# A change to a kernel

A Trainium2 kernel in raw Bass. Each change is traced through the code before it is run; then its result is given, and at the end why.

## The inputs

From the reference program:

~~~python
D_MODEL = 2048
BATCH = 1
SEQ = 256
DEPTH = 1
D_MIX = D_MODEL
D_RWKV = D_MIX // 2
RWKV_HEAD = 64
RWKV_HEADS = D_RWKV // RWKV_HEAD
D_POOL = D_MIX - D_RWKV
POOL_WINDOWS = (2, 4, 8, 16)
N_POOL_GROUPS = len(POOL_WINDOWS)
POOL_GROUP = D_POOL // N_POOL_GROUPS
DECAY_LORA = max(32, int(round(1.8 * D_RWKV ** 0.5 / 32)) * 32)
AAA_LORA = max(32, int(round(1.8 * D_RWKV ** 0.5 / 32)) * 32)
GATE_LORA = max(32, int(round(0.6 * D_RWKV ** 0.8 / 32)) * 32)
RWKV_SPLITS = (D_RWKV, 2 * D_RWKV, 3 * D_RWKV, 3 * D_RWKV + DECAY_LORA, 3 * D_RWKV + DECAY_LORA + AAA_LORA)
N_RWKV_COLS = 3 * D_RWKV + DECAY_LORA + AAA_LORA + GATE_LORA
D_IN = N_RWKV_COLS + D_POOL
D_FF = ((8 * D_MODEL // 3 + 255) // 256) * 256
CONV_WIDTH = 3
N_MOD = 6
RMS_EPS = 1e-6
GN_EPS = 64e-5
L2_EPS = 1e-12
D_CONV = D_MODEL // 2
N_HEADS = 16
N_KV_HEADS = 4
HEAD_DIM = 64
D_ATTN = N_HEADS * HEAD_DIM
D_KV = N_KV_HEADS * HEAD_DIM
WINDOW = 128
BLOCK = 128
ROPE_THETA = 10000.0
EPS = 1e-6
def setup_inputs(seed=0):
    out = dict(first_inputs(seed))
    for name, value in second_inputs(seed + 1).items():
        if name != "x":
            out[name + "_2"] = value
    return out
def setup_inputs(seed=0):
    import zlib
    import numpy as np
    out = dict(_drawn_inputs(seed))
    spreads = {}
    factors = {'a0': 3.887,
     'ln_x_w': 3.633,
     'ln_x_b': 8.0,
     'pool_b': 8.0,
     'conv_b': 7.147,
     'norm_mix_g_2': 2.962,
     'b_gate_2': 8.0,
     'sink_logits_2': 64.0,
     'norm_ffn_g_2': 14.03,
     'ffn_conv_b_2': 13.757,
     'norm_final_g_2': 7.875}
    for name, (base, spread) in spreads.items():
        noise = np.random.default_rng([zlib.crc32(name.encode()), seed]).standard_normal(out[name].shape)
        drawn = base * np.exp(spread * noise) if base else spread * noise
        out[name] = jnp.asarray(drawn.astype(out[name].dtype))
    for name, factor in factors.items():
        out[name] = (out[name] * factor).astype(out[name].dtype)
    return out
~~~

## The kernel

This version passes the check below. Parts that the changes do not touch are left out, as marked.

~~~python
from contextlib import ExitStack
import concourse.bass as bass
from concourse import mybir
ALU = mybir.AluOpType
ACT = mybir.ActivationFunctionType
AX = mybir.AxisListType
F32 = mybir.dt.float32
F32R = mybir.dt.float32r
P = 128
T = 256
DM = 2048
KT = DM // P
HEAD = 64
# ... lines 14 to 20 left out
CH = 64
CHUNK = 2048
HALF = CHUNK // 2
RING = 4
DKT = 15
# ... lines 26 to 77 left out
for _name, _ in PHASES:
# ... lines 79 to 123 left out
def blocks_program(nc, stream, x_in, param_in, lora_in, pool_w_in, pool_inv_in, res_in, wkv_in, att_in, out):
    with ExitStack() as ctx:
        def sb(name, shape, dt=F32):
            return ctx.enter_context(nc.sbuf_tensor(name, shape, dt))
        def sem(name):
            return ctx.enter_context(nc.semaphore(name))
# ... lines 130 to 146 left out
        wssq = sb("wssq", [P, T])
# ... lines 148 to 153 left out
        def layout(at=0):
            top = [at]
# ... lines 156 to 169 left out
        rec = layout()
        mix = rec("mix", [P, KT, T])
        g_sb = rec("g_sb", [P, NR, T])
        aa = rec("aa", [P, NR, T])
        kraw = rec("kraw", [P, 2, T])
        rraw = rec("rraw", [P, 2, T])
        vraw = rec("vraw", [P, 2, T])
        ar = rec("ar", [P, 2, 4, 2, CH])
        bk = rec("bk", [P, 2, 2, T])
        nb = rec("nb", [P, 8, 4, CH])
        tinv = rec("tinv", [P, 8, CH])
        tinvt = rec("tinvt", [P, 8, CH])
        zmat = rec("zmat", [P, 8, CH])
        tok = rec("tok", [P, 4, 3, P])
        bm = rec("bm", [P, 2, 8, CH])
# ... lines 185 to 191 stand in the diff
        t2 = rec("t2", [P, 2, T])
        dc = rec("dc", [P, 2, 4])
        cw = rec("cw", [P, N_CWKV])
        kk, bv, t1 = yb[:, 0:2], yb[:, 2:4], ft[:, :]
        lora_w = layout(places["nb"])("lora_w", [P, 3, DR])
        lora_x = layout(places["tok"])("lora_x", [P, 3, T])
        pool_w = layout(places["aa"])("pool_w", [P, NPOOL, 2, 2, P])
# ... lines 199 to 214 left out
        ident = res[:, 0:128]
        ones = res[:, 128:256]
        headones = res[:, 256:384]
# ... lines 218 to 224 left out
        bank = [ctx.enter_context(nc.psum_tensor(f"bank{n}", [P, 512], F32)) for n in range(8)]
        aux, ada = bank[2], bank[3]
        work = bank[4:8]
        raw_full = [sem(f"raw_full{n}") for n in range(RING)]
        x_loaded, par_loaded, res_loaded = sem("x_loaded"), sem("par_loaded"), sem("res_loaded")
        lora_loaded, wkv_loaded = sem("lora_loaded"), sem("wkv_loaded")
        pool_loaded, att_loaded = sem("pool_loaded"), sem("att_loaded")
        out_stored = sem("out_stored")
        hi_ready, lo_ready, half_used, tile_sum = sem("hi_ready"), sem("lo_ready"), sem("half_used"), sem("tile_sum")
        token_shifted, tapped, opened, gate_ready = sem("token_shifted"), sem("tapped"), sem("opened"), sem("gate_ready")
        ada_used, ada_copied, ada_turned, mod_ready = sem("ada_used"), sem("ada_copied"), sem("ada_turned"), sem("mod_ready")
        crep_ready, derived = sem("crep_ready"), sem("derived")
        sq_ready, ssq_ready, stat_ready, std_ready = sem("sq_ready"), sem("ssq_ready"), sem("stat_ready"), sem("std_ready")
        normed, ahi_ready, a_ready = sem("normed"), sem("ahi_ready"), sem("a_ready")
        xnew = sem("xnew")
        scaled, gated, silu_ready = sem("scaled"), sem("gated"), sem("silu_ready")
        ffhi_ready, ff_ready = sem("ffhi_ready"), sem("ff_ready")
        dve_chain, pool_chain = sem("dve_chain"), sem("pool_chain")
        second_mean, second_std = sem("second_mean"), sem("second_std")
        pe_held, pool_held = sem("pe_held"), sem("pool_held")
        lora_act, lora_mm, lora_out = sem("lora_act"), sem("lora_mm"), sem("lora_out")
        cumulated, decays, kk_sq, kk_sum, kk_norm = sem("cumulated"), sem("decays"), sem("kk_sq"), sem("kk_sum"), sem("kk_norm")
        bonus_in, bonus_sum, bonus_added, prep_done = sem("bonus_in"), sem("bonus_sum"), sem("bonus_added"), sem("prep_done")
# ... lines 248 to 254 stand in the diff
        pool_z, pool_mm, pool_out = sem("pool_z"), sem("pool_mm"), sem("pool_out")
        rot_mm, roped, vt_mm, vt_ready = sem("rot_mm"), sem("roped"), sem("vt_mm"), sem("vt_ready")
        score_mm, masked, shifted, expd, divided = sem("score_mm"), sem("masked"), sem("shifted"), sem("expd"), sem("divided")
        av_mm, av_ready = sem("av_mm"), sem("av_ready")
        kk_half, kk_raw, normed_y, convolved = sem("kk_half"), sem("kk_raw"), sem("normed_y"), sem("convolved")
        yahi_ready, ya_ready, merged = sem("yahi_ready"), sem("ya_ready"), sem("merged")
        pt_mm, pt_ready, o_mm, oahi_ready, oa_ready = sem("pt_mm"), sem("pt_ready"), sem("o_mm"), sem("oahi_ready"), sem("oa_ready")
# ... lines 262 to 274 left out
        def pcol(name, n, count=1):
            return par[:, bass.ds(PCOL[name] + n, count)] if not isinstance(n, int) else par[:, PCOL[name] + n:PCOL[name] + n + count]
        def one(t, n):
            if isinstance(n, int):
                return t[:, n]
            return t[:, bass.ds(n, 1)].rearrange("p o n -> p (o n)")
        def col(t, n):
            return t[:, n:n + 1] if isinstance(n, int) else t[:, bass.ds(n, 1)]
        def flat(t):
            return t.rearrange("p a b -> p (a b)")
        def kept(t, n):
            return t[:, n:n + 2] if isinstance(n, int) else t[:, bass.ds(n, 2)]
# ... lines 287 to 290 left out
        def make_chain(eng, counter):
            now = {"n": 0, "i": 0, "per": 0, "due": 0}
            def link(ins):
                now["n"] += 1
                ins.then_inc(counter, 1)
                eng.wait_ge(counter, now["n"] + now["per"] * now["i"])
# ... lines 297 to 309 left out
        def _(sp):
            sp.dma_start(par[:], param_in).then_inc(par_loaded, 16)
            sp.dma_start(res[:], res_in).then_inc(res_loaded, 16)
            def load(r):
                static, i, per = r
                four = static - PLACE[FIRST_CHUNK["wout"]]
                if 0 <= four < 4:
                    first, kt = RAW[FIRST_CHUNK["wout"]], WOUT_ORDER[4 * four]
                    src = stream[first:first + 4, :, kt * P:(kt + 4) * P].rearrange("j p n -> p j n")
                    dst = raw[:, static % RING].rearrange("p (j k) n -> p j (k n)", j=4)
                    sp.dma_start(dst, src).then_inc(raw_full[static % RING], 16)
                    return
                dst = raw[:, static % RING].rearrange("p k n -> p (k n)")
                if isinstance(i, int):
                    src = stream[source(static + per * i)]
                else:
                    src = stream[bass.ds(per * i + source(static), 1)].rearrange("o p n -> p (o n)")
                sp.dma_start(dst, src).then_inc(raw_full[static % RING], 16)
# ... lines 328 to 360 left out
        def _(pe):
# ... lines 362 to 397 left out
            def ada_chunk(r, n):
# ... lines 399 to 402 left out
                src = raw[:, r % RING].rearrange("p k n -> p (k n)")
# ... lines 404 to 441 left out
            def lora_gate(j):
                pe.wait_ge(lora_out, 12 if j < 2 else 16)
                for p in range(2):
                    d = (2 * j + p) * P
                    dst = work[j % 4][:, p * T:(p + 1) * T]
# ... lines 447 to 450 left out
            def hold(signal, value):
                pe.wait_ge(signal, value)
                pe.sem_inc(pe_held, 1)
            def products_step(g):
                hold(prep_done, g + 1)
                for m in range(8):
                    q, p, hh = m // 4, m // 2 % 2, m % 2
                    rows = slice(64 * q, 64 * q + 64)
                    for e in range(2):
                        c = 2 * hh + e
                        for w in range(2):
                            dst = work[m // 2][64 * e:64 * e + 64, (m % 2) * 256 + w * 128:(m % 2) * 256 + w * 128 + 128]
                            mm = nc.tensor.matmul(dst, bk[rows, p, w, c * CH:(c + 1) * CH],
                                                  ar[rows, p, c].rearrange("p a t -> p (a t)"), start=True, stop=True,
                                                  tile_position=(64 * q, 64 * e))
                    if m % 2 == 1:
                        mm.then_inc(products, 1)
            def turn_step(g):
                pe.wait_ge(products_masked, 4 * g + 4)
                hold(token_shifted, LORA_CHUNKS + 6 + 6 * g)
                for n in range(12):
                    ph, w = n // 3, n % 3
                    p, hh = ph // 2, ph % 2
                    cols = slice(hh * P, hh * P + P)
                    src = vraw[:, p, cols] if w == 2 else bk[:, p, w, cols]
                    mm = nc.tensor.transpose(work[n // 4][:, (n % 4) * P:(n % 4 + 1) * P], src, ident)
                    if n % 4 == 3:
                        mm.then_inc(turned, 1)
            def pairs():
                for m in range(8):
                    for e in range(2):
                        yield m, slice(64 * e, 64 * e + 64), (64 * e, 64 * e)
            def z_step(g, level):
                hold(level_ready, 6 * g + level + 1)
                if level == 0:
                    for m, e, at in pairs():
                        mm = nc.tensor.matmul(work[3][e, m * CH:(m + 1) * CH], bm[e, 0, m], eye[e, :], start=True,
                                              stop=True, tile_position=at)
                else:
                    hold(level_done, 6 * g + level)
                    if level == 1:
                        hold(tok_ready, 3 * g + 3)
                    for m, e, at in pairs():
                        mm = nc.tensor.matmul(work[0][e, m * CH:(m + 1) * CH], bm[e, level % 2, m], tinvt[e, m], start=True,
                                              stop=True, tile_position=at)
                mm.then_inc(level_z, 1)
            def t_step(g, level):
                hold(level_zs, 5 * g + level)
                if level < 5:
                    for m, e, at in pairs():
                        mm = nc.tensor.matmul(work[2][e, m * CH:(m + 1) * CH], tinv[e, m], zmat[e, m], start=True,
                                              stop=True, tile_position=at)
                    mm.then_inc(level_t, 1)
                for m, e, at in pairs():
                    mm = nc.tensor.matmul(work[1][e, m * CH:(m + 1) * CH], zmat[e, m], tinv[e, m], start=True, stop=True,
                                          tile_position=at)
                mm.then_inc(level_t, 1)
            def rows_of(c):
                hh, e = c // 2, c % 2
                return 64 * e, [(4 * q + 2 * p + hh, p, q, 2 * p + hh) for p in range(2) for q in range(2)]
            def av_step(g):
                hold(level_done, 6 * g + 1)
                for c in range(4):
                    e, heads = rows_of(c)
                    for m, p, q, ph in heads:
                        at = ((c // 2) * 4 + 2 * p + q) * CH
                        mm = nc.tensor.matmul(work[3][e:e + 64, at:at + CH], nb[e:e + 64, m, 2],
                                              tok[e:e + 64, ph, 2, 64 * q:64 * q + 64], start=True, stop=True,
# ... lines 519 to 569 stand in the diff
            def mean_step(g):
                pe.wait_ge(y_ready, g + 1)
                if g == NGROUP - 1:
                    pe.wait_ge(mod_ready, 6)
                else:
                    pe.wait_ge(kk_norm, g + 2)
                head_sum(t2).then_inc(mean_sum, 1)
# ... lines 577 to 584 left out
                pe.wait_ge(bonus_in, i + 1)
                if i:
                    pe.wait_ge(gn_std, i)
                head_sum(t1).then_inc(bonus_sum, 1)
            def recurrence_step(n, g):
                first = {0: (products_step, ()), 1: (z_step, (0,)), 2: (t_step, (1,)), 3: (t_step, (2,)),
                         4: (t_step, (3,)), 5: (t_step, (4,)), 6: (t_step, (5,)), 7: (u_step, (0,)),
# ... lines 592 to 598 stand in the diff
                    if n in steps:
                        step, more = steps[n]
                        step(g, *more)
                    if part == 0 and n in between:
                        between[n](g)
                    if (n, part) in states:
                        s_step(g, states[n, part])
                        y_step(g, states[n, part])
                    if (n, part) == (12, 0):
                        y_step(g, 3)
                    yield part
# ... lines 610 to 753 left out
            with pe.Fori(0, 4) as i:
                for n in range(8):
# ... lines 756 to 758 left out
                    pair = ya2 if n % 2 == 0 else oa2
# ... lines 760 to 767 left out
        def _(act):
# ... lines 769 to 784 left out
            def fill_hi(fill, shift):
# ... lines 786 to 788 left out
                with act.Fori(0, 4) as i:
                    for q in range(4):
                        act.wait_ge(normed, 16 * (f if f == 0 else f - 1 if f < 4 else f - 2) + q + 1 + 4 * i)
                        if shift is None:
                            nc.scalar.activation(one(ahi, 4 * i + q), yb[:, q], ACT.Copy).then_inc(ahi_ready, 1)
# ... lines 794 to 813 left out
            def copy_ada(n):
# ... lines 815 to 817 left out
                nc.scalar.activation(ada_row[:], ada[:, :], ACT.Copy).then_inc(ada_copied, 1)
# ... lines 819 to 835 left out
            def lora_decay(j):
                act.wait_ge(lora_mm, j + 1)
                for w, (dst, bias) in enumerate(((mix, "w0"), (aa, "a0"))):
                    for p in range(2):
                        nc.scalar.activation(dst[:, 2 * j + p], work[2 * (j % 2) + w][:, p * T:(p + 1) * T], ACT.Sigmoid,
                                             bias=pcol(bias, 2 * j + p)).then_inc(lora_out, 1)
            def shifted_tile(s, m):
# ... lines 843 to 846 left out
                dst = (kraw, rraw, vraw)[m // 2][:, m % 2]
# ... lines 848 to 852 left out
                nc.scalar.activation(dst, joined[:, t % 2], ACT.Identity, scale=col(om_mu, 3 + 8 * (m // 2) + m % 2 + 2 * s))\
                    .then_inc(scaled, 1)
            def turned_out(g):
                for b in range(3):
                    act.wait_ge(turned, 3 * g + b + 1)
                    nc.scalar.activation(tok[:].rearrange("p a b c -> p (a b c)")[:, 512 * b:512 * b + 512], work[b][:, :], ACT.Copy)\
                        .then_inc(tok_ready, 1)
            def keys_out(g):
                act.wait_ge(av_mm, g + 1)
                nc.scalar.activation(av[:].rearrange("p a h t -> p (a h t)"), work[3][:, :], ACT.Copy).then_inc(av_ready, 1)
            def variance_in(g):
                act.wait_ge(centred, g + 1)
                nc.scalar.activation(flat(zmat[:]), flat(t2[:]), ACT.Square).then_inc(var_in, 1)
            def group_std(g):
                act.wait_ge(var_sum, g + 1)
                nc.scalar.activation(flat(zmat[:]), aux[:, :], ACT.Sqrt, bias=gn_eps, scale=1.0 / HEAD).then_inc(gn_std, 1)
            def group_affine(g):
                act.wait_ge(gn_out, 1 + g)
                for p in range(2):
# ... lines 872 to 885 left out
            def high_parts(s, n):
                h = half_started(s, n)
                if h is None or (h % 2 and s and s < SEGMENTS - 1):
# ... lines 889 to 898 left out
            def mixed_high(first, count):
                nc.scalar.activation(ahi[:, first:first + count], mix[:, first:first + count], ACT.Copy).then_inc(ahi_ready, count)
            def segment(s):
                g, last = s - 1, s == SEGMENTS - 1
                for n in range(17):
# ... lines 904 to 906 left out
                    if m is not None:
# ... lines 908 to 917 left out
                    if n == 2 and not last:
                        decay_out(s)
                    if n == (7 if s else 5) and not last:
                        square_keys(s)
                    if n == (8 if s else 6) and not last:
                        key_norm(s)
                    if last and n == 1:
                        act.dma_start(pool_w[:].rearrange("p g a b n -> p (g a b n)"), pool_w_in).then_inc(pool_loaded, 16)
                        act.dma_start(flat(pool_inv[:]), pool_inv_in).then_inc(pool_loaded, 16)
                    if s and n == 12:
                        variance_in(g)
                        if last:
                            act.wait_ge(half_used, READ_BEFORE["mixed"])
                            act.wait_ge(mixed, NGROUP - 1)
                            mixed_high(0, 4)
                    if s and n == 13:
                        group_std(g)
                    if s and n == 14:
# ... lines 936 to 958 left out
            def residual_square(phase, name, j, i):
                act.wait_ge(tile_sum, FIRST_TILE[phase] + j + 1 + 4 * i)
                s = SUMS.index(name)
                if j < 2 and isinstance(i, int) and i == 0:
# ... lines 963 to 968 left out
            def up(phase, conv, bias, tap, which):
# ... lines 970 to 976 left out
                def high(p, i):
                    act.wait_ge(gated, which * NF + p + 1 + 2 * i)
                    nc.scalar.activation(one(ffhi, p + 2 * i), ft[:, p], ACT.Copy).then_inc(ffhi_ready, 1)
# ... lines 980 to 1017 left out
            nc.scalar.activation(wssq[:], wssq[:], ACT.Sqrt, bias=rms_eps, scale=1.0 / DM).then_inc(second_std, 1)
# ... lines 1019 to 1021 left out
            with act.Fori(0, 2) as i:
                for n in range(24):
                    lead("cvb", n, i, 12)
                    if n % 6 == 5:
                        act.wait_ge(opened, n // 6 + 1 + 4 * i)
                        nc.scalar.activation(one(yahi, n // 6 + 4 * i), ft[:, (n // 6) % 2], ACT.Copy).then_inc(yahi_ready, 1)
            act.wait_ge(vt_mm, 1)
            nc.scalar.activation(flat(vtok[:]), work[1][:, :], ACT.Copy).then_inc(vt_ready, 1)
            def attend(n, i, kv):
# ... lines 1031 to 1039 left out
                if n == 4:
                    for e in range(2):
# ... lines 1042 to 1045 left out
                        nc.scalar.activation(flat(pt[:, 2 * e:2 * e + 2]), work[1 + e][:, :], ACT.Copy).then_inc(pt_ready, 1)
                if n == 6:
                    act.wait_ge(o_mm, j + 1)
                    nc.scalar.activation(one(oahi, j), work[3][:, 0:T], ACT.Copy).then_inc(oahi_ready, 1)
# ... lines 1050 to 1064 left out
            with act.Fori(0, 4) as i:
                for n in range(8):
                    lead("ao", n, i, 4)
                    if n % 2 == 1:
                        act.wait_ge(merged, n // 2 + 1 + 4 * i)
                        nc.scalar.activation(one(ahi, n // 2 + 4 * i), ft[:, (n // 2) % 2], ACT.Copy).then_inc(ahi_ready, 1)
# ... lines 1071 to 1077 left out
        def _(dve):
# ... lines 1079 to 1090 left out
            def join(dst, phase, j, i=0, per=0):
                dve.wait_ge(half_used, 2 * FIRST_CHUNK[phase] + (j + 1) * HALVES[phase] + HALVES[phase] * per * i)
                halves = tile_bank(FIRST_TILE[phase] + j).rearrange("p (h t) -> p t h", h=2)
                nc.vector.tensor_reduce(dst, halves, AX.X, ALU.add).then_inc(tile_sum, 1)
# ... lines 1095 to 1123 left out
            nc.vector.tensor_scalar(om_mu[:], pcol("mu", 0, 27), -1.0, 1.0, ALU.mult, ALU.add).then_inc(derived, 1)
            nc.vector.tensor_scalar(om_ka[:], pcol("k_a", 0, NR), -1.0, 1.0, ALU.mult, ALU.add).then_inc(derived, 1)
            nc.vector.tensor_tensor(pbs[:], pcol("pool_b", 0, NR), pcol("pool_scale", 0, NR), ALU.mult).then_inc(derived, 1)
            dve.wait_ge(derived, 3)
            def mod_columns(n):
                dve.wait_ge(ada_turned, n + 1)
                src = aux[:, :].rearrange("p (b g r) -> p g b r", b=4, g=4)[:, :, :, 0]
                dst = mod[:, n].rearrange("p (g b) -> p g b", g=4)
                bias = pcol("b_ada", KT * n, KT).rearrange("p (g b) -> p g b", g=4)
                nc.vector.tensor_tensor(dst, src, bias, ALU.add).then_inc(mod_ready, 1)
# ... lines 1134 to 1144 left out
            def token_shift(dst, t, mu):
                nc.vector.scalar_tensor_tensor(out=dst[:, 1:T], in0=joined[:, t % 2, 0:T - 1], scalar=mu, in1=dst[:, 1:T],
                                               op0=ALU.mult, op1=ALU.add).then_inc(token_shifted, 1)
# ... lines 1148 to 1153 left out
            def preparation(n, i):
                late = 1 if i else 0
                if n == 1:
# ... lines 1157 to 1159 left out
                    for p in range(2):
                        ins = nc.vector.tensor_tensor_scan(en[:, p], scanmask, one(mix, p + 2 * i), 0.0, ALU.mult, ALU.add)
# ... lines 1162 to 1190 left out
                if n == 14:
                    chunks = "p a (c t) -> p (a c) t"
                    arv = ar[:].rearrange("p a c w t -> p (a c) w t")
# ... lines 1194 to 1196 left out
                    nc.vector.tensor_copy(dc[:].rearrange("p a c -> p (a c)"), ep[:].rearrange(chunks, c=4)[:, :, CH - 1])\
# ... lines 1198 to 1202 left out
            def masked_products(g):
                for b in range(4):
                    dve.wait_ge(products, 4 * g + b + 1)
                    nc.vector.tensor_tensor(nb[:, 2 * b:2 * b + 2].rearrange("p m w t -> p m (w t)"),
                                            work[b][:, :].rearrange("p (m x) -> p m x", m=2),
                                            prodmask.unsqueeze(1).to_broadcast([P, 2, 256]), ALU.mult).then_inc(products_masked, 1)
            eyes = eye.unsqueeze(1).to_broadcast([P, 8, CH])
            def mats(b):
                return b[:, :].rearrange("p (m t) -> p m t", m=8)
            def level_start(g):
                dve.wait_ge(level_ready, 6 * g + 1)
                link(nc.vector.tensor_tensor(tinv[:], bm[:, 0], eyes, ALU.add))
                dve.wait_ge(level_z, 6 * g + 1)
                nc.vector.tensor_tensor(tinvt[:], mats(work[3]), eyes, ALU.add).then_inc(level_done, 1)
# ... lines 1217 to 1219 left out
            def level_add(g, level):
                dve.wait_ge(level_t, 9 * g + 2 * level - 1)
                if level < 5:
                    nc.vector.tensor_tensor(tinvt[:], tinvt[:], mats(work[2]), ALU.add).then_inc(level_done, 1)
                    dve.wait_ge(level_t, 9 * g + 2 * level)
                    link(nc.vector.tensor_tensor(tinv[:], tinv[:], mats(work[1]), ALU.add))
                else:
# ... lines 1227 to 1235 stand in the diff
                e = 64 * (c % 2)
                dve.wait_ge(u_mm, 4 * g + c + 1)
                nc.vector.tensor_copy(us[e:e + 64].rearrange("p h t -> p (h t)"), work[1][e:e + 64, 0:256]).then_inc(u_ready, 1)
# ... lines 1239 to 1247 stand in the diff
            def centre(g):
                dve.wait_ge(mean_sum, g + 1)
                nc.vector.scalar_tensor_tensor(out=flat(t2[:]), in0=aux[:, :], scalar=-1.0 / HEAD, in1=flat(t2[:]), op0=ALU.mult,
                                               op1=ALU.add).then_inc(centred, 1)
            def normalise(g):
                dve.wait_ge(gn_std, g + 1)
                link(nc.vector.reciprocal(zmat[:], zmat[:]))
                nc.vector.tensor_tensor(flat(t2[:]), flat(t2[:]), flat(zmat[:]), ALU.mult).then_inc(gn_out, 1)
            def finish_group(g):
                dve.wait_ge(normed_y, 2 * g + 2)
                link(nc.vector.tensor_tensor(t2[:], t2[:], bv, ALU.add))
                nc.vector.tensor_tensor(kept(mix, 2 * g), t2[:], kept(g_sb, 2 * g), ALU.mult).then_inc(mixed, 1)
            def recurrence(n, g):
                if n == 0:
                    masked_products(g)
                if n == 1:
                    level_start(g)
                    level_copy(g, 1)
                if 2 <= n <= 6:
# ... lines 1267 to 1282 stand in the diff
                    s_out(g, 2)
                if n == 11:
                    r_out(g, 3)
                    u_out(g, 3)
                if n == 12:
                    y_out(g)
                    centre(g)
# ... lines 1290 to 1293 left out
            def joined_tile(s, m):
# ... lines 1295 to 1299 left out
                nc.vector.tensor_reduce(mix[:, NR + pooled] if kept_whole else joined[:, t % 2], halves, AX.X, ALU.add)\
# ... lines 1301 to 1307 left out
            def segment(s):
                last = s == SEGMENTS - 1
                for n in range(17):
                    h = half_started(s, n) if n < 16 else None
                    if h is not None:
                        cut_lo(2 * FIRST_CHUNK["wkv"] + wkv_half(s, h) + 2)
                    m = tile_at(s, n)
                    if m is not None:
                        joined_tile(s, m)
                    if n == 16:
                        if m is not None:
# ... lines 1319 to 1326 left out
                    if m is not None:
# ... lines 1328 to 1337 left out
            def mixed_low(first, count, at):
                dve.wait_ge(ahi_ready, 16 * FILLS.index("mixed") + at + count)
# ... lines 1340 to 1350 left out
            def residual_tile(phase, j, i, scale):
                t = FIRST_TILE[phase] + j
                dst = one(x, j + 4 * i)
                def add(half):
# ... lines 1355 to 1359 left out
                add(large_half(t)).then_inc(tile_sum, 1)
# ... lines 1361 to 1375 left out
            def up(phase, conv, taps, which):
# ... lines 1377 to 1383 left out
                def taps_of(j, i):
                    dve.wait_ge(scaled, SCALED[phase] + j + 1 + 4 * i)
                    for m, (tap, back) in enumerate(taps):
                        dst, src = (slice(back, T), slice(0, T - back)) if back > 0 else (slice(0, T + back), slice(-back, T))
                        ins = nc.vector.scalar_tensor_tensor(out=yb[:, j, dst], in0=joined[:, j % 2, src],
# ... lines 1389 to 1392 left out
                    ins.then_inc(tapped, 1)
# ... lines 1394 to 1441 left out
            nc.vector.tensor_tensor(wssq[:], wssq[:], rstd[:], ALU.mult).then_inc(second_mean, 1)
# ... lines 1443 to 1451 left out
            with dve.Fori(0, 2) as i:
                enter(i, 0, 12)
                for n in range(24):
# ... lines 1455 to 1460 left out
                    if n % 6 == 3:
# ... lines 1462 to 1466 left out
                        nc.vector.scalar_tensor_tensor(out=yb[:, 2, 0:T - 1], in0=yb[:, 1, 1:T], scalar=pcol("conv_a_w", cvj + 2),
                                                       in1=yb[:, 2, 0:T - 1], op0=ALU.mult, op1=ALU.add).then_inc(convolved, 1)
# ... lines 1469 to 1475 left out
            def rope(dst, src, turned_bank):
                link(nc.vector.tensor_tensor(turned_rot, turned_bank, sin, ALU.mult))
                link(nc.vector.tensor_tensor(dst, src, cos, ALU.mult))
                nc.vector.tensor_tensor(dst, dst, turned_rot, ALU.add).then_inc(roped, 1)
# ... lines 1480 to 1487 left out
            def attend(n, i, kv):
# ... lines 1489 to 1495 left out
                if n == 1:
                    for e in range(2):
# ... lines 1498 to 1500 left out
                        nc.vector.scalar_tensor_tensor(out=flat(prob[:, e]), in0=work[1 + e][:, :], scalar=HEAD ** -0.5, in1=band,
                                                       op0=ALU.mult, op1=ALU.add).then_inc(masked, 1)
# ... lines 1503 to 1509 left out
                if n == 3:
# ... lines 1511 to 1513 left out
                    for m in range(4):
                        ins = nc.vector.tensor_scalar(prob[:, m // 2, m % 2], prob[:, m // 2, m % 2], small[:, 12 + m:13 + m], None,
# ... lines 1516 to 1518 left out
                    ins.then_inc(divided, 1)
# ... lines 1520 to 1537 left out
            with dve.Fori(0, 4) as i:
                enter(i, 0, 8)
                for n in range(8):
# ... lines 1541 to 1543 left out
                    part = (n // 2) % 2
                    join(yb[:, 2 * part + n % 2], "ao", n, i, 8)
                    dve.wait_ge(tile_sum, t + 1 + 8 * i)
                    link(nc.vector.tensor_tensor(yb[:, 2 * part + n % 2], yb[:, 2 * part + n % 2], one(gates, ct + KT * (n % 2)),
                                                 ALU.mult))
                    if n % 2 == 1:
                        nc.vector.tensor_tensor(ft[:, part], yb[:, 2 * part], yb[:, 2 * part + 1], ALU.add).then_inc(merged, 1)
                        dve.wait_ge(ahi_ready, 16 * FILLS.index("gmix") + n // 2 + 1 + 4 * i)
                        nc.vector.tensor_tensor(one(alo, ct), ft[:, part], one(ahi, ct).bitcast(F32), ALU.subtract).then_inc(a_ready, 1)
# ... lines 1553 to 1561 left out
        def _(pool):
            link, enter, leave = make_chain(pool, pool_chain)
            def sum_squares(name):
# ... lines 1565 to 1567 left out
                if name == "x2":
                    link(nc.gpsimd.memset(wssq[:], 0.0))
                nc.gpsimd.memset(ssq[:], 0.0).then_inc(ssq_ready, 1)
                with pool.Fori(0, 8) as i:
                    enter(i, 0, 2 if name == "x2" else 0)
                    for q in range(2):
                        pool.wait_ge(sq_ready, 16 * s + q + 1 + 2 * i)
                        if name == "x2":
                            link(nc.gpsimd.tensor_tensor(wssq[:], wssq[:], yb[:, q], ALU.add))
                        pool.wait_ge(ssq_ready, 17 * s + q + 1 + 2 * i)
                        nc.gpsimd.tensor_tensor(ssq[:], ssq[:], ft[:, q], ALU.add).then_inc(ssq_ready, 1)
# ... lines 1579 to 1588 stand in the diff
                        pool.wait_ge(level_z, 6 * g + level - 1)
                        pool.wait_ge(level_done, 6 * g + level - 1)
                    mask = cw[:, 256 + CH * level:256 + CH * (level + 1)].unsqueeze(1).to_broadcast([P, 8, CH])
                    nc.gpsimd.tensor_tensor(bm[:, level % 2], nb[:, :, 0], mask, ALU.mult).then_inc(level_ready, 1)
            levels(0)
            with pool.Fori(1, NGROUP) as i:
                levels(i)
# ... lines 1596 to 1598 left out
            for j in range(NPOOL):
# ... lines 1600 to 1603 left out
                src, dst = pad_a, pad_b
                for level in range(j + 1):
                    step = 1 << level
                    link(nc.gpsimd.tensor_tensor(dst[:, :, 16:16 + T], src[:, :, 16:16 + T], src[:, :, 16 - step:16 + T - step], ALU.add))
                    src, dst = dst, src
                link(nc.gpsimd.tensor_tensor(dst[:, :, 16:16 + T], src[:, :, 16:16 + T],
                                             pool_inv[:, j].unsqueeze(1).to_broadcast([P, 2, T]), ALU.mult))
                nc.gpsimd.tensor_tensor(u, dst[:, :, 16:16 + T], u, ALU.subtract).then_inc(pool_z, 1)
# ... lines 1612 to 1624 left out
def _down_chunks(w):
# ... lines 1626 to 1629 left out
    for c in range(3):
        part = t[:, :, DKT * c:DKT * c + DKT]
        m = part.shape[2]
        out[:, c, :, 0:min(m, 8)] = part[:, :, 0:8]
        out[:, c, :, 8:8 + m - 8] = part[:, :, 8:m]
# ... lines 1635 to 1661 left out
def kernel(**inputs):
# ... lines 1663 to 1675 left out
    cols = np.concatenate([np.arange(64 * h, 64 * h + 64) for h in order])
# ... lines 1677 to 1692 left out
    at = 0
# ... lines 1694 to 1740 left out
~~~

## The check

Each version is built for the chip and then run in the instruction-level simulator with its race detector on. The run must end, and the outputs must be finite and agree with the reference within bounds. A version can fail by a data race, a semaphore race, a deadlock, NaN or inf, wrong values, a read of memory that it has not written, or a refusal by the build. The simulator fills memory that was never written with NaN and refuses most reads of bytes that still belong to an earlier tile. The race detector takes semaphore waits and drains, with what follows from them, as order. Queue order serves between TensorE's matmuls and transposes, except in the row-tile case below; on another engine it does not order a compute instruction's write after an earlier compute instruction's read, whatever the distance. It also counts as data races, when nothing orders them, two engines on one PSUM bank and 32-partition quadrant, reads included; two matmuls from different row tiles of one tiling mode into one bank and quadrant; and two Pool instructions in which different Q7 cores both read or both write the same 16 partitions, the cores being counted from each operand's start partition. A wait on an engine's compute instruction covers its earlier compute instructions. Most reads of SBUF or PSUM bytes last written under another tensor's name are refused, padding included.

## Change 1, to the kernel above

~~~diff
--- before.py
+++ after.py
@@ -185,7 +185,8 @@
         rs = rec("rs", [P, 4, CH])
         us = rec("us", [P, 4, CH])
         av = rec("av", [P, 2, 4, CH])
-        state = rec("state", [P, 2, 2, P])
+        state = rec("state", [P, 2, 2, HEAD])
+        faded = rec("faded", [P, 2, HEAD])
         ep = rec("ep", [P, 2, T])
         ea = rec("ea", [P, 2, T])
         en = rec("en", [P, 2, T])
@@ -248,7 +249,7 @@
         products, products_masked, turned, tok_ready = sem("products"), sem("products_masked"), sem("turned"), sem("tok_ready")
         level_ready, level_z, level_zs, level_t, level_done = (
             sem("level_ready"), sem("level_z"), sem("level_zs"), sem("level_t"), sem("level_done"))
-        state_zero, r_mm, r_ready, u_mm, u_ready = sem("state_zero"), sem("r_mm"), sem("r_ready"), sem("u_mm"), sem("u_ready")
+        r_mm, r_ready, u_mm, u_ready = sem("r_mm"), sem("r_ready"), sem("u_mm"), sem("u_ready")
         s_mm, s_ready, y_mm, y_ready = sem("s_mm"), sem("s_ready"), sem("y_mm"), sem("y_ready")
         mean_sum, centred, var_in, var_sum, gn_std, gn_out, mixed = (
             sem("mean_sum"), sem("centred"), sem("var_in"), sem("var_sum"), sem("gn_std"), sem("gn_out"), sem("mixed"))
@@ -519,51 +520,55 @@
                                               tile_position=(e, e))
                 mm.then_inc(av_mm, 1)
             def r_step(g, c):
-                if c == 0:
-                    hold(state_zero, g + 1)
-                    hold(level_done, 6 * g + 6)
-                else:
-                    hold(s_ready, 3 * g + c)
-                e, _ = rows_of(c)
-                for p in range(2):
-                    mm = nc.tensor.matmul(work[0][e:e + 64, p * P:(p + 1) * P], ar[:, p, c, 0], state[:, c % 2, p],
-                                          start=True, stop=True, tile_position=(0, e))
-                mm.then_inc(r_mm, 1)
-            def u_step(g, c):
-                hold(r_ready, 4 * g + c + 1)
+                hold(s_ready, 3 * g + c)
                 e, heads = rows_of(c)
                 for m, p, q, ph in heads:
                     at = (2 * p + q) * CH
-                    mm = nc.tensor.matmul(work[1][e:e + 64, at:at + CH], tinv[e:e + 64, m], rs[e:e + 64, 2 * p + q],
+                    rows = slice(64 * q, 64 * q + 64)
+                    mm = nc.tensor.matmul(work[0][e:e + 64, at:at + CH], ar[rows, p, c, 0], state[rows, c % 2, p],
+                                          start=True, stop=True, tile_position=(64 * q, e))
+                mm.then_inc(r_mm, 1)
+            def u_step(g, c):
+                e, heads = rows_of(c)
+                if c == 0:
+                    hold(level_done, 6 * g + 6)
+                    hold(av_ready, g + 1)
+                else:
+                    hold(r_ready, 3 * g + c)
+                for m, p, q, ph in heads:
+                    at = (2 * p + q) * CH
+                    src = av[e:e + 64, 0, 2 * p + q] if c == 0 else rs[e:e + 64, 2 * p + q]
+                    mm = nc.tensor.matmul(work[1][e:e + 64, at:at + CH], tinv[e:e + 64, m], src,
                                           start=True, stop=True, tile_position=(e, e))
                 mm.then_inc(u_mm, 1)
             def s_step(g, c):
                 hold(u_ready, 4 * g + c + 1)
-                e, _ = rows_of(c)
-                for p in range(2):
-                    dst = work[2][:, p * P:(p + 1) * P]
-                    ph = 2 * p + c // 2
-                    nc.tensor.matmul(dst, tok[e:e + 64, ph, 1], tok[e:e + 64, ph, 2], start=True, stop=False,
-                                     tile_position=(e, 0))
-                    nc.tensor.matmul(dst, tok[e:e + 64, ph, 0], us[e:e + 64, 2 * p:2 * p + 2].rearrange("p h t -> p (h t)"),
-                                     start=False, stop=False, tile_position=(e, 0))
-                    mm = nc.tensor.matmul(dst, ident, state[:, c % 2, p], start=False, stop=True, tile_position=(0, 0))
+                e, heads = rows_of(c)
+                for keys, values, pair in ((1, None, 0), (0, us, 0), (1, None, 1), (0, us, 1)):
+                    for m, p, q, ph in heads[2 * pair:2 * pair + 2]:
+                        cols = slice(64 * q, 64 * q + 64)
+                        rhs = tok[e:e + 64, ph, 2, cols] if values is None else values[e:e + 64, 2 * p + q]
+                        mm = nc.tensor.matmul(work[2][cols, p * HEAD:(p + 1) * HEAD], tok[e:e + 64, ph, keys, cols], rhs,
+                                              start=values is None, stop=values is not None, tile_position=(e, 64 * q))
                 mm.then_inc(s_mm, 1)
             def y_step(g, c):
                 hold(u_ready, 4 * g + c + 1)
                 if c == 0:
                     hold(av_ready, g + 1)
                 e, heads = rows_of(c)
-                for m, p, q, ph in heads:
-                    cols = slice(p * T + c * CH, p * T + (c + 1) * CH)
-                    if q == 0:
-                        nc.tensor.matmul(work[3][:, cols], state[:, c % 2, p], ar[:, p, c, 1], start=True, stop=False,
-                                         tile_position=(0, 0))
-                    dst = work[3][64 * q:64 * q + 64, cols]
-                    nc.tensor.matmul(dst, tok[e:e + 64, ph, 2, 64 * q:64 * q + 64], nb[e:e + 64, m, 3], start=False,
-                                     stop=False, tile_position=(e, 64 * q))
-                    mm = nc.tensor.matmul(dst, us[e:e + 64, 2 * p + q], nb[e:e + 64, m, 1], start=False, stop=True,
-                                          tile_position=(e, 64 * q))
+                for pair, part in [(pair, part) for pair in range(2) for part in range(1 if c == 0 else 0, 3)]:
+                    for m, p, q, ph in heads[2 * pair:2 * pair + 2]:
+                        rows = slice(64 * q, 64 * q + 64)
+                        dst = work[3][rows, p * T + c * CH:p * T + (c + 1) * CH]
+                        if part == 0:
+                            mm = nc.tensor.matmul(dst, state[rows, c % 2, p], ar[rows, p, c, 1], start=True, stop=False,
+                                                  tile_position=(64 * q, 64 * q))
+                        elif part == 1:
+                            mm = nc.tensor.matmul(dst, tok[e:e + 64, ph, 2, rows], nb[e:e + 64, m, 3], start=c == 0, stop=False,
+                                                  tile_position=(e, 64 * q))
+                        else:
+                            mm = nc.tensor.matmul(dst, us[e:e + 64, 2 * p + q], nb[e:e + 64, m, 1], start=False, stop=True,
+                                                  tile_position=(e, 64 * q))
                 mm.then_inc(y_mm, 1)
             def head_sum(src):
                 return nc.tensor.matmul(aux[:, :], headones, flat(src[:, :]), start=True, stop=True)
@@ -592,7 +597,7 @@
                          8: (r_step, (1,)), 10: (u_step, (2,)), 11: (r_step, (3,)), 13: (var_step, ())}
                 between = {3: av_step}
                 then = {0: (turn_step, ()), 1: (z_step, (1,)), 2: (z_step, (2,)), 3: (z_step, (3,)), 4: (z_step, (4,)),
-                        5: (z_step, (5,)), 6: (r_step, (0,)), 8: (u_step, (1,)), 9: (r_step, (2,)), 11: (u_step, (3,)),
+                        5: (z_step, (5,)), 8: (u_step, (1,)), 9: (r_step, (2,)), 11: (u_step, (3,)),
                         12: (mean_step, ())}
                 states = {(7, 1): 0, (9, 0): 1, (10, 1): 2}
                 for part, steps in ((0, first), (1, then)):
@@ -1227,9 +1232,7 @@
                     nc.vector.tensor_tensor(tinv[:], tinv[:], mats(work[1]), ALU.add).then_inc(level_done, 1)
             def r_out(g, c):
                 e = 64 * (c % 2)
-                dve.wait_ge(r_mm, 4 * g + c + 1)
-                if c == 0:
-                    dve.wait_ge(av_ready, g + 1)
+                dve.wait_ge(r_mm, 3 * g + c)
                 nc.vector.tensor_tensor(rs[e:e + 64], work[0][e:e + 64, 0:256].rearrange("p (h t) -> p h t", h=4),
                                         av[e:e + 64, c // 2], ALU.add).then_inc(r_ready, 1)
             def u_out(g, c):
@@ -1239,9 +1242,19 @@
             def s_out(g, c):
                 dve.wait_ge(s_mm, 3 * g + c + 1)
                 for p in range(2):
-                    ins = nc.vector.scalar_tensor_tensor(out=state[:, (c + 1) % 2, p], in0=work[2][:, p * P:(p + 1) * P],
-                                                         scalar=dc[:, p, c:c + 1], in1=headones, op0=ALU.mult, op1=ALU.mult)
+                    fresh, fade = work[2][:, p * HEAD:(p + 1) * HEAD], dc[:, p, c:c + 1]
+                    new = state[:, (c + 1) % 2, p]
+                    if c == 0:
+                        ins = nc.vector.tensor_scalar(new, fresh, fade, None, ALU.mult)
+                    else:
+                        ins = nc.vector.scalar_tensor_tensor(out=new, in0=fresh, scalar=fade, in1=faded[:, p], op0=ALU.mult,
+                                                             op1=ALU.add)
                 ins.then_inc(s_ready, 1)
+            def fade(g, c):
+                dve.wait_ge(s_ready, 3 * g + c)
+                for p in range(2):
+                    ins = nc.vector.tensor_scalar(faded[:, p], state[:, c % 2, p], dc[:, p, c:c + 1], None, ALU.mult)
+                link(ins)
             def y_out(g):
                 dve.wait_ge(y_mm, 4 * g + 4)
                 nc.vector.tensor_copy(flat(t2[:]), work[3][:, :]).then_inc(y_ready, 1)
@@ -1267,16 +1280,16 @@
                     level_add(g, n - 1)
                     if n < 6:
                         level_copy(g, n)
-                    else:
-                        r_out(g, 0)
                 if n == 7:
                     u_out(g, 0)
                     s_out(g, 0)
                 if n == 8:
+                    fade(g, 1)
                     r_out(g, 1)
                     u_out(g, 1)
                 if n == 9:
                     s_out(g, 1)
+                    fade(g, 2)
                     r_out(g, 2)
                 if n == 10:
                     u_out(g, 2)
@@ -1579,10 +1592,6 @@
                     leave(0, 8)
             sum_squares("x0")
             def levels(g):
-                if not isinstance(g, int) or g:
-                    pool.wait_ge(y_mm, 4 * g)
-                    pool.sem_inc(pool_held, 1)
-                nc.gpsimd.memset(state[:, 0], 0.0).then_inc(state_zero, 1)
                 pool.wait_ge(products_masked, 4 * g + 4)
                 for level in range(6):
                     if level >= 2:
~~~

### Trace

1. Hunks in order.
   - SBUF: `state` goes from [P,2,2,128] to [P,2,2,64]; `faded` [P,2,64] is new.
   - Semaphore `state_zero` is removed.
   - PE `r_step`: the c = 0 case is gone. It uses work[0], 64-row operands and tile `(64 * q, e)`.
   - PE `u_step`: c = 0 reads `av`, the others read `rs`; bank work[1].
   - PE `s_step`: 64-wide outputs in work[2], tile `(e, 64 * q)`; the `ident` matmul is gone.
   - PE `y_step`: three parts into work[3]; part 0 has tile `(64 * q, 64 * q)`.
   - The PE schedule drops `6: (r_step, (0,))`.
   - DVE: `r_out` counts 3 per group, `s_out` is rewritten, `fade` is added, and the calls are rearranged.
   - Pool: the `y_mm` wait, the `pool_held` increment and the memset of `state` are removed.

2. Space. `state` was 2·2·128·4 = 2048 bytes per partition and is now 1024. `faded` adds 2·64·4 = 512. The sum shrinks by 512 bytes, so there is room.

3. Does the `r_mm` / `r_ready` numbering hold? `r_step` runs for c = 1, 2, 3, so group g ends at 3g+3. `dve.wait_ge(r_mm, 3 * g + c)` wants 1, 2, 3 at g = 0 and 4, 5, 6 at g = 1. `hold(r_ready, 3 * g + c)` in `u_step` matches the three `r_out` increments. `s_ready` still rises for c = 0, 1, 2 (three per group), so `hold(s_ready, 3 * g + c)` with c = 1..3 is exact. No cycle appears: `u_step(0)` needs `level_done` 6g+6 and `av_ready`, and both come before it.

4. Is `state` read before it is written, now that the memset is gone? `s_out(g, 0)` writes `state[:, 1]` with a plain `tensor_scalar`, `s_out(g, 1)` writes `state[:, 0]`, and `s_out(g, 2)` writes `state[:, 1]`. Reads are at `c % 2` for c = 1, 2, 3, that is 1, 0, 1, each after its `s_ready`. `y_step` skips part 0 at c = 0. No old or unwritten bytes are read.

5. `faded`: `fade(g, 1)` at n = 8 writes it and `link` waits for the second write, which covers the first. `s_out(g, 1)` reads it at n = 9. `fade(g, 2)` waits for `s_ready` 3g+2, the increment of the reading `s_out(g, 1)`, so the write after read is ordered. In the next group `fade(g+1, 1)` waits for 3g+4, past `s_out(g, 2)`. Whether a chain count elsewhere must grow for the two added links lies in left-out lines.

6. Removed Pool wait on `y_mm`. It ordered the memset against PE reads of `state`, and the memset is gone with it. For `bm` at g ≥ 1, `products_masked` 4g+4 remains. DVE reaches `masked_products(g)` after the previous group's `y_out`, which waited for `y_mm`. The earlier reads are therefore still covered.

7. Accumulation in `s_step` at c = 0 (e = 0). For pair 0, the key-1 matmuls start q = 0 into partitions 0:64 and q = 1 into 64:128, then the `us` matmuls add. Pair 1 starts only after pair 0's sums are issued complete. As the Trainium skill says of PSUM, a starting matmul clears the written bits over the bank in the quadrants it writes, not the data. Pair 0's columns are finished, so nothing is lost. The row tile is e throughout one step, and both halves use distinct quadrants. Successive steps change e, but `hold(u_ready, ...)` follows a later `u_mm`, which covers the earlier `s_step`. This place is sound.

8. `r_step` at its first trip, g = 0, c = 1: e = 64, and `heads` yields (p,q) = (0,0), (0,1), (1,0), (1,1). The matmuls are:
   - q = 0: rows 0:64, tile (0, 64), dst work[0][64:128, 0:64].
   - q = 1: rows 64:128, tile (64, 64), dst work[0][64:128, 64:128].
   - p = 1 repeats this at columns 128 and 192.

   All four have 64 contraction rows and 64 output columns, so they share one tiling mode. Row tiles 0 and 64 both write bank work[0], quadrants 2 and 3. Do disjoint columns help? The Trainium skill's PSUM page says different row tiles may not access one bank at the same time, that software must synchronise them, and that hardware measurements show collisions per bank and quadrant rather than per address.

9. Is anything between those matmuls an order? The only wait is `hold(s_ready, 3 * g + c)` ahead of the loop. The loop body is a bare `nc.tensor.matmul`, and `mm.then_inc(r_mm, 1)` comes after the last one. Queue order does not serve across row tiles of one tiling mode in one bank and quadrant. The old code used all 128 rows with `tile_position=(0, e)`, hence a single row tile.

10. Contrast with neighbours. `products_step` also has tiles (64q, 64e), but its bank is `work[m // 2]` with q = m // 4: banks 0 and 1 take q = 0, banks 2 and 3 take q = 1. `z_step`, `t_step`, `u_step` and `av_step` use (e, e) at partitions e, one row tile per quadrant. Only the new code mixes them.

11. `y_step` at g = 0, c = 1 (e = 64): part 0 for q = 0 has tile (0, 0) into work[3][0:64]; part 1 for q = 0 has tile (64, 0) into the same partitions and the very same columns. Again there are two row tiles of one mode in one bank and quadrant, with no wait between them. At c = 2 (e = 0) the same happens for q = 1. The old state matmul used the full array, a different tiling mode. At c = 0 all parts use row tile 0, so the first trip is clean.

12. Operand legality: `state[rows, ...]` and `ar[rows, ...]` both start at partition 64q, matching the tile row, and the outputs start at e or 64q, matching the tile column. `s_out` takes a single PSUM input beside SBUF `faded` and the pointer scalar. Nothing here would be refused.

13. Weighing. Values, counts, initialisation and space hold on the printed lines. The unordered row tiles of `r_step(0, 1)` in work[0] should be met first, at n = 8 of the first group, before `y_step(0, 1)` repeats the fault in work[3]. Both are present on every schedule, because no wait separates the matmuls. The forecast is a data race.

Verdict before the run: it fails with a data race (chance of passing: 5 in 100).

### Result

The version failed with a data race.

~~~text
PsumBankConflict: PSUM bank conflict (core 0): PE WRITE(bank4) and the earlier PE WRITE(bank4) both use PSUM bank 4, partitions 64-95, and nothing orders them: the earlier instruction is PE instruction #1049 and engine PE is only synchronized with PE instructions through #1031. PSUM collision: two Tensor Engine matmuls from different row tiles (stationary operands at SBUF partitions 0 and 64, tiling mode 64x64) write the same PSUM bank quadrant (partitions 64-127 and 64-127) without ordering. The PE array runs different row tiles of one tiling mode concurrently; on trn2 this is NRT error 1004 (PSUM_COLLISION) at 4 or more fp32 columns per matmul and silently wrong sums at 1-2 columns.
Prior Instruction I-1646 :  PE Matmult out=[dt.float32@bank4_set+32768:[[512, 64], [1, 64]]] in=[dt.float32@state_67_set+128:[[256, 64], [1, 64]], dt.float32@ar_56_set+128:[[1024, 64], [1, 64]]] start_tensor_calc=True stop_tensor_calc=True tile_size=(64, 64) tile_position=(0, 64) 
Current Instruction I-1647 :  PE Matmult out=[dt.float32@bank4_set+32832:[[512, 64], [1, 64]]] in=[dt.float32@state_67_set+16512:[[256, 64], [1, 64]], dt.float32@ar_56_set+65664:[[1024, 64], [1, 64]]] start_tensor_calc=True stop_tensor_calc=True tile_size=(64, 64) tile_position=(64, 64) 
~~~

## Trying a fix

Steps 8 and 9 found this fault: I-1646 and I-1647 are the q = 0 and q = 1 matmuls of `r_step(0, 1)`, with `state` from partitions 0 and 64 and `bank4` as `work[0]`. Step 11's mixture in `y_step` has the same fault, so both places need completion waits wherever the row tile changes.

~~~diff
--- before.py
+++ after.py
@@ -251,4 +251,5 @@
             sem("level_ready"), sem("level_z"), sem("level_zs"), sem("level_t"), sem("level_done"))
         r_mm, r_ready, u_mm, u_ready = sem("r_mm"), sem("r_ready"), sem("u_mm"), sem("u_ready")
+        row_done = sem("row_done")
         s_mm, s_ready, y_mm, y_ready = sem("s_mm"), sem("s_ready"), sem("y_mm"), sem("y_ready")
         mean_sum, centred, var_in, var_sum, gn_std, gn_out, mixed = (
@@ -523,9 +524,13 @@
                 hold(s_ready, 3 * g + c)
                 e, heads = rows_of(c)
-                for m, p, q, ph in heads:
-                    at = (2 * p + q) * CH
-                    rows = slice(64 * q, 64 * q + 64)
-                    mm = nc.tensor.matmul(work[0][e:e + 64, at:at + CH], ar[rows, p, c, 0], state[rows, c % 2, p],
-                                          start=True, stop=True, tile_position=(64 * q, e))
+                for half in range(2):
+                    for m, p, q, ph in heads[half::2]:
+                        at = (2 * p + q) * CH
+                        rows = slice(64 * q, 64 * q + 64)
+                        mm = nc.tensor.matmul(work[0][e:e + 64, at:at + CH], ar[rows, p, c, 0], state[rows, c % 2, p],
+                                              start=True, stop=True, tile_position=(64 * q, e))
+                    if half == 0:
+                        mm.then_inc(row_done, 1)
+                        pe.wait_ge(row_done, 9 * g + 3 * c - 2)
                 mm.then_inc(r_mm, 1)
             def u_step(g, c):
@@ -557,17 +562,23 @@
                     hold(av_ready, g + 1)
                 e, heads = rows_of(c)
-                for pair, part in [(pair, part) for pair in range(2) for part in range(1 if c == 0 else 0, 3)]:
-                    for m, p, q, ph in heads[2 * pair:2 * pair + 2]:
-                        rows = slice(64 * q, 64 * q + 64)
-                        dst = work[3][rows, p * T + c * CH:p * T + (c + 1) * CH]
-                        if part == 0:
-                            mm = nc.tensor.matmul(dst, state[rows, c % 2, p], ar[rows, p, c, 1], start=True, stop=False,
-                                                  tile_position=(64 * q, 64 * q))
-                        elif part == 1:
-                            mm = nc.tensor.matmul(dst, tok[e:e + 64, ph, 2, rows], nb[e:e + 64, m, 3], start=c == 0, stop=False,
-                                                  tile_position=(e, 64 * q))
-                        else:
-                            mm = nc.tensor.matmul(dst, us[e:e + 64, 2 * p + q], nb[e:e + 64, m, 1], start=False, stop=True,
-                                                  tile_position=(e, 64 * q))
+                for pair in range(2):
+                    parts = (1, 2) if c == 0 else ((0, 1, 2), (1, 2, 0))[pair]
+                    for part in parts:
+                        start, stop = part == parts[0], part == parts[-1]
+                        for m, p, q, ph in heads[2 * pair:2 * pair + 2]:
+                            rows = slice(64 * q, 64 * q + 64)
+                            dst = work[3][rows, p * T + c * CH:p * T + (c + 1) * CH]
+                            if part == 0:
+                                mm = nc.tensor.matmul(dst, state[rows, c % 2, p], ar[rows, p, c, 1], start=start, stop=stop,
+                                                      tile_position=(64 * q, 64 * q))
+                            elif part == 1:
+                                mm = nc.tensor.matmul(dst, tok[e:e + 64, ph, 2, rows], nb[e:e + 64, m, 3], start=start, stop=stop,
+                                                      tile_position=(e, 64 * q))
+                            else:
+                                mm = nc.tensor.matmul(dst, us[e:e + 64, 2 * p + q], nb[e:e + 64, m, 1], start=start, stop=stop,
+                                                      tile_position=(e, 64 * q))
+                        if c and part == 2 * pair:
+                            mm.then_inc(row_done, 1)
+                            pe.wait_ge(row_done, 9 * g + 3 * c - 1 + pair)
                 mm.then_inc(y_mm, 1)
             def head_sum(src):
~~~

The waits separate the row tiles in both banks. Each c from 1 to 3 adds one increment in `r_step` and two in `y_step`, in that issue order, so nine per group match the wait values. Pair 1 starts only after pair 0's sums are complete, and its state product comes last without a start, so no open sum is lost. `row_done` takes the place of the removed `state_zero`. The remaining risk is likely in left-out chain counts for the two `fade` links. Chance of passing: 82 in 100.

The patched version passed the check.

The run confirms that waits in `r_step` and `y_step` cure the fault with the compact `state` kept; the patched version was not run on a chip. No run tested the `y_step` hunk alone. "Need completion waits wherever the row tile changes" is false: separate banks also serve, and q = 0 and q = 1 of part 0 write different quadrants, with no wait between them. The forecast guessed at left-out chain counts.

## Why change 1 failed

The rule that decides is in the check's text and the Trainium skill's PSUM page: queue order does not serve between row tiles of one tiling mode in one bank and quadrant, and disjoint columns do not help. The removed `r_step` used all 128 rows at `tile_position=(0, e)`, so it had one row tile.

A chip would be harmed: the message gives error 1004 at 4 or more fp32 columns, and here there are 64.

The trace in hindsight. The forecast was right, by the right cause. Steps 8 and 9 decided it.

One phrase is too broad. Step 10's "Only the new code mixes them" holds between two waits, but not across steps: the removed `y_step` also wrote `work[3]` at `(e, 64 * q)`, with e = 0 at c = 0 and e = 64 at c = 1; `hold(u_ready, 4 * g + c + 1)` stood between the steps.

Step 11's second fault, in `y_step(0, 1)`, was never reported by a run, since the failing version stopped before it; the patched version orders it with waits. Step 5 left the chain count to left-out lines. The patched version keeps the printed `fade` calls and passed, so no complaint arose there.

To carry over. When a full-height matmul is split into 64-row tiles, list row tile, bank and output quadrants for every pair of matmuls with no drain and no wait that covers the earlier one between them, adjacent or not; two row tiles of one mode in one bank and quadrant need a wait that covers the earlier matmul or an explicit drain between them, or separate banks or quadrants, or a single row tile, even on disjoint columns.
